# A change to a kernel

A Trainium2 kernel in raw Bass. Each change is traced through the code before it is run; then its result is given, and at the end why.

## The inputs

From the reference program:

~~~python
D_MODEL = 1024
BATCH = 1
SEQ = 1024
DEPTH = 1
HEAD_DIM = 64
N_HEADS_DIL = 8
N_HEADS_NA = 8
D_DIL = N_HEADS_DIL * HEAD_DIM
D_NA = N_HEADS_NA * HEAD_DIM
D_MIX = D_DIL + D_NA
DIL_PATTERNS = ((128, 1), (512, 4), (2048, 16))
DIL_BLOCK = 64
GRID_W = 64
NA_KH = 8
NA_KW = 16
NA_QCB = NA_KW
NA_KCB = 2 * NA_KW
D_FF = 2816
N_MOD = 9
DEEPNORM_ALPHA = (2.0 * DEPTH) ** 0.25
DEEPNORM_BETA = (8.0 * DEPTH) ** -0.25
LN_EPS = 1e-5
NEG_INF = -1e30
kernel_name = "hybrid_dilated_neighbourhood_macaron_encoder"
_drawn_inputs = setup_inputs
def setup_inputs(seed: int = 0) -> dict:
    key = jax.random.key(seed)
    ks = jax.random.split(key, 20)
    f32 = jnp.float32
    L, D = DEPTH, D_MODEL
    def nrm(k, shape, scale):
        return jax.random.normal(k, shape, f32) * scale
    x = nrm(ks[0], (BATCH, SEQ, D), 1.0)
    c = nrm(ks[1], (BATCH, D), 1.0)
    w_ada = nrm(ks[2], (L, D, N_MOD * D), D ** -0.5)
    b_ada = nrm(ks[3], (L, N_MOD * D), 0.02)
    ffn1_w_gate = nrm(ks[4], (L, D, D_FF), D ** -0.5 * DEEPNORM_BETA)
    ffn1_w_up = nrm(ks[5], (L, D, D_FF), D ** -0.5 * DEEPNORM_BETA)
    ffn1_w_down = nrm(ks[6], (L, D_FF, D), D_FF ** -0.5 * DEEPNORM_BETA)
    qk_a = nrm(ks[7], (L, D, 2 * D_DIL), D ** -0.5)
    v_a = nrm(ks[8], (L, D, D_DIL), D ** -0.5 * DEEPNORM_BETA)
    qk_b = nrm(ks[9], (L, D, 2 * D_NA), D ** -0.5)
    v_b = nrm(ks[10], (L, D, D_NA), D ** -0.5 * DEEPNORM_BETA)
    w_in = jnp.concatenate([qk_a, v_a, qk_b, v_b], axis=-1)
    rpb = nrm(ks[11], (L, N_HEADS_NA, 2 * NA_KH - 1, 2 * NA_KW - 1), 0.1)
    w_out = nrm(ks[12], (L, D_MIX, D), D_MIX ** -0.5 * DEEPNORM_BETA)
    ffn2_w_gate = nrm(ks[13], (L, D, D_FF), D ** -0.5 * DEEPNORM_BETA)
    ffn2_w_up = nrm(ks[14], (L, D, D_FF), D ** -0.5 * DEEPNORM_BETA)
    ffn2_w_down = nrm(ks[15], (L, D_FF, D), D_FF ** -0.5 * DEEPNORM_BETA)
    ln_g = 1.0 + nrm(ks[16], (L, 3, D), 0.02)
    ln_b = nrm(ks[17], (L, 3, D), 0.02)
    return {"x": x, "c": c, "w_ada": w_ada, "b_ada": b_ada,
            "ffn1_w_gate": ffn1_w_gate, "ffn1_w_up": ffn1_w_up, "ffn1_w_down": ffn1_w_down,
            "w_in": w_in, "rpb": rpb, "w_out": w_out,
            "ffn2_w_gate": ffn2_w_gate, "ffn2_w_up": ffn2_w_up, "ffn2_w_down": ffn2_w_down,
            "ln_g": ln_g, "ln_b": ln_b}
def setup_inputs(seed=0):
    import zlib
    import numpy as np
    out = dict(_drawn_inputs(seed))
    spreads = {}
    factors = {'b_ada': 8.0, 'rpb': 8.0}
    for name, (base, spread) in spreads.items():
        noise = np.random.default_rng([zlib.crc32(name.encode()), seed]).standard_normal(out[name].shape)
        drawn = base * np.exp(spread * noise) if base else spread * noise
        out[name] = __import__('jax').numpy.asarray(drawn.astype(out[name].dtype))
    for name, factor in factors.items():
        out[name] = (out[name] * factor).astype(out[name].dtype)
    return out
~~~

## The kernel

This version passes the check below. Parts that the changes do not touch are left out, as marked.

~~~python
import math
from contextlib import ExitStack
import concourse.bass as bass
import concourse.mybir as mybir
import numpy as np
F32 = mybir.dt.float32
F32R = mybir.dt.float32r
ALU = mybir.AluOpType
ACT = mybir.ActivationFunctionType
AX = mybir.AxisListType
P = 128
S = 1024
D = 1024
F = 2816
N_MOD = 9
KT = D // P
TT = S // P
NB = 512
HALVES = S // NB
# ... lines 20 to 23 left out
M_FIRST = N_MOD * D - M_LATER
ALPHA = 2.0 ** 0.25
EPS = 1e-5
HD = 64
HEADS = 8
HP = HEADS // 2
BIG = 1e30
CL = 4
CQ = P // CL
CK = S // CL
BAND = 256
BAND_W = 384
CLS_W = CK + CK - CQ
A_W = BAND_W + CLS_W
A_PAD = 2 * A_W + 256
NAT = (0, 1, TT - 2, TT - 1)
OFFS = tuple(range(HD, S - P - HD + 1, P))
A_VT = len(NAT) + len(OFFS) + 2 * CL
ROWS, COLS = 16, 64
QR, QC = 8, 16
KH, KW = 8, 16
KR, KC = 12, 32
B_K = KR * KC
CBS = COLS // QC
RBS = ROWS // QR
RC = 4
TAB_R, TAB_W = 23, 64
# ... lines 51 to 53 left out
KIND = (0, 1, 1, 2)
# ... lines 55 to 61 left out
    count = (np.abs(rel_cls) <= 64).astype(np.float64) + (rel_cls % 4 == 0)
# ... lines 63 to 65 left out
        cls = np.where(count > 0, s * 4 * np.abs(rel_cls) - np.log(np.maximum(count, 1)), BIG)
        at = (h % 2) * A_W
# ... lines 68 to 72 left out
        for cb in range(CBS):
# ... lines 74 to 85 left out
    def sb(self, name, shape, dt=F32):
        return self.stack.enter_context(self.nc.sbuf_tensor(name, shape, dt))
    def ps(self, name, shape, dt=F32):
        return self.stack.enter_context(self.nc.psum_tensor(name, shape, dt))
    def sem(self, name):
        return self.nc.alloc_semaphore(name=name)
# ... lines 92 to 95 left out
    rows = M_FIRST // P
    in_ld, w_ld = top.sem("m_in_ld"), [top.sem(f"m_w_ld{b}") for b in range(n)]
    x_ld = [top.sem(f"m_x_ld{t}") for t in range(TT)]
    b_ld, grid_ld, summed = top.sem("m_b_ld"), top.sem("m_grid_ld"), top.sem("m_summed")
# ... lines 100 to 102 left out
    zeroed, neg = top.sem("m_zeroed"), top.sem("m_neg")
# ... lines 104 to 107 left out
        grid = a.sb("m_grid", [rows, P])
# ... lines 109 to 112 left out
        raw = a.sb("m_raw", [HEADS, nr, nw])
# ... lines 114 to 210 left out
        self.count = 0
# ... lines 212 to 232 left out
        first, last = self.groups[g][0], self.groups[g][-1]
        mean, var, std, y_, a_, b_, r, nb = (self.sm[:, first:last + 1, i] for i in range(12, 20))
# ... lines 235 to 242 left out
        self.nc.scalar.activation(to, of, ACT.Identity, bias=self.sm[:, t, 19:20],
                                  scale=self.sm[:, t, 18:19]).then_inc(self.normed, 1)
class Leaving:
    ON_POOL = 2
    def __init__(self, nc, top, a, tag, acc, rows, lng, lnb, out=None):
        self.nc, self.acc, self.rows, self.lng, self.lnb, self.out = nc, acc, rows, lng, lnb, out
# ... lines 249 to 255 left out
    def store(self, sp):
        if self.out is None:
            return
        for t in range(TT):
            if t < self.ON_POOL:
                sp.wait_ge(self.shifted_p, t + 1)
            else:
                sp.wait_ge(self.shifted_v, (t + 1 if t < TT - 2 else TT) - self.ON_POOL)
            sp.dma_start(self.out[P * t:P * t + P, :], self.acc[:, t, :]).then_inc(self.stored, 16)
        sp.wait_ge(self.stored, 16 * TT)
    def affine(self, pool):
        nc, acc, rows = self.nc, self.acc, self.rows
# ... lines 268 to 287 left out
    def finish(self, dve, first=ON_POOL):
# ... lines 289 to 299 left out
def boundary_phase(nc, top, tag, acc, mod_col, ident, ut_hi, ut_lo, enter, nrm=None, store=None, prefetch=None,
                   loaded=(), split_first=None, begin=None, mods=None):
    def sem(name):
        return top.sem(f"{tag}_{name}")
    stored, scaled = sem("stored"), sem("scaled")
    ready = nrm is not None
    tr_done, hi_done, lo_done = sem("tr"), sem("hi"), sem("lo")
    mod_done = [sem("mod_v"), sem("mod_s")]
    w_hi, w_lo = sem("w_hi"), sem("w_lo")
# ... lines 309 to 311 left out
    MB = 4
# ... lines 313 to 442 left out
    def sb(self, name, shape, dt=F32):
        out = self.at(name, shape, self.end - self.base, dt)
        self.end += -(-4 * math.prod(shape[1:]) // 32) * 32
        return out
    def at(self, name, shape, offset, dt=F32):
        return self.nc.alloc_sbuf_tensor_at(name, shape, dt, offset=self.base + offset)
NU_F = 2 * PAIRS
HK = KT // 2
# ... lines 451 to 455 left out
PLAIN = 16
# ... lines 457 to 469 left out
        self.raw = m.sb(tag + "_raw", [P, 2, KT, 2 * P])
# ... lines 471 to 495 left out
        self.rows = m.at(tag + "_rows", [P, 2, D], at_h + 4 * SLOT * 6)
# ... lines 497 to 503 left out
def ffn_phase(nc, top, tag, mem, weights, j_mod, gate, resid, acc, mod_col, ident, hid, h_in, ada, lng, lnb, out,
              ready, keep):
    def sem(name):
        return top.sem(f"{tag}_{name}")
    seq = product_order()
    at = {x: PLAIN + n for n, x in enumerate(seq)}
# ... lines 510 to 514 left out
    raw, ops, sums, uh, ul, b1m, nrm = mem.raw, mem.ops, mem.sums, mem.uh, mem.ul, mem.b1m, mem.nrm
    flat = acc[:, :, :].rearrange("p t d -> p (t d)").rearrange("p (b n) -> p b n", n=NB)
# ... lines 517 to 536 left out
    tr_done, mod_done = sem("tr"), [sem("mod_v"), sem("mod_s")]
    hi0, lo0, hi_a, lo_a, hi_b, lo_b = sem("hi0"), sem("lo0"), sem("hi_a"), sem("lo_a"), sem("hi_b"), sem("lo_b")
    t_done, t_hi, t_lo = sem("t_done"), sem("t_hi"), sem("t_lo")
    s_done, w_hi, w_lo, mm = sem("s_done"), sem("w_hi"), sem("w_lo"), sem("mm")
# ... lines 541 to 547 left out
    AW = 256
# ... lines 549 to 553 left out
        a_ld, b_ld, a_st = ([sem(f"{x}{i}") for i in range(2)] for x in ("a_ld", "b_ld", "a_st"))
        a_mm, a_part, a_row = sem("a_mm"), sem("a_part"), sem("a_row")
    with ExitStack() as st:
# ... lines 557 to 561 left out
        TURN = (6, 7, 2, 5)
# ... lines 563 to 916 left out
            def out_of_banks(j, i):
                s = j % 2
                if i == 2:
                    combine(j, 0, c11, YB[s], t1_out, t_(j, 0), at[j, 2])
                if i == 3:
                    combine(j, 1, c12, ZB[s], t2_out, t_(j, 2), at[j, 3])
                if i == 7:
                    combine(j, 2, c22, XB[s], t5_out, t_(j, 1), at[j, 7])
                if i == 4 and j % 2:
                    q = j // 2
                    dve.wait_ge(mm, at[j, 4] + 1)
                    dve.wait_ge(c21_s, q)
                    dve.wait_ge(p_st[3], 16 * q)
                    nc.vector.tensor_tensor(prod(3), sil(3), ps[:, XB[s], :], ALU.mult).then_inc(pr, 1)
# ... lines 931 to 1072 left out
        def _(pe):
            def turn(y):
                if ln is not None:
                    pe.wait_ge(ln.normed, TT // 2 * (y // KT + 1))
                if y >= 4:
                    pe.wait_ge(mod_done[y % 2], (y - 4) // 2 + 1)
                k = y if y < KT else half1(y)
                for g in range(TT // 2):
                    done = nc.tensor.transpose(ps[:, TURN[y % 4], P * g:P * g + P],
                                               nrm[y // KT][:, g, P * k:P * k + P], ident[:, :])
                done.then_inc(tr_done, 1)
            def multiply(bank, o, high, low, fresh, closed):
                wh, wl = op(o)
                for k in range(HK):
                    for m, (l, r) in enumerate(((wh, high), (wh, low), (wl, high))):
                        done = nc.tensor.matmul(ps[:, bank, :], l[:, k, :], r[:, k, :],
                                                start=fresh and k == 0 and m == 0,
                                                stop=closed and k == HK - 1 and m == 2, skip_group_check=True)
                done.then_inc(mm, 1)
            def plain_product(p):
                half, kk, j, f = plain(p)
                o = p % 8
                pe.wait_ge(w_lo, o + 1)
# ... lines 1096 to 1104 left out
            def product(j, i):
                s, u = j % 2, j - 2
                pe.wait_ge(w_lo, op_at(j, i) + 1)
# ... lines 1108 to 1133 left out
            def modulate(h):
# ... lines 1135 to 1140 left out
                for j in range(4):
                    k = HK * (h % 2) + j
                    done = nc.tensor.matmul(ps[32 * j:32 * j + 1, 6 + c % 2, 0:AW], cs[:, k:k + 1], aws[h % 2][:, j, :],
                                            start=h % 2 == 0, stop=h % 2 == 1, skip_group_check=True)
                done.then_inc(a_mm, 1)
# ... lines 1146 to 1158 left out
            def bank_free(b):
                if b < 3:
                    pe.wait_ge((c21_s, c11, c12)[b], (PAIRS - 1, NU_F - 3, NU_F - 3)[b])
                elif b < 6:
                    pe.wait_ge((pr, c11, c12)[b - 3], (4 * PAIRS, NU_F - 2, NU_F - 2)[b - 3])
                else:
                    if ada is not None:
                        pe.wait_ge(a_row, ROUNDS)
            def down(n, tiles):
# ... lines 1168 to 1170 left out
                for b in [2 * t + i for t in tiles for i in range(2)]:
                    if p == 0 and g == 0:
                        bank_free(b)
                    elif p == 0:
                        pe.wait_ge(d_gated, b + 1)
                    t = b // 2
                    for c in range(2):
                        for m, (l, r) in enumerate(((mem.hdh, mem.wdh), (mem.hdh, mem.wdl), (mem.hdl, mem.wdh))):
                            done = nc.tensor.matmul(ps[:, b, :], l[n % 3][:, c, P * t:P * t + P],
# ... lines 1180 to 1182 left out
                    if n < 2 * PAIRS - LAST or n == 2 * PAIRS - 1:
                        done.then_inc(d_mm, 1)
            for n in range(2 * PAIRS - LAST):
                down(n, range(4))
            for tiles in ((0, 1), (2,), (3,)):
                for n in range(2 * PAIRS - LAST, 2 * PAIRS):
                    down(n, tiles)
def band_start(t):
    return min(max(P * t - HD, 0), S - BAND)
def value_tiles_a():
    return ([(P * n, 1) for n in NAT] + [(o, 1) for o in OFFS]
            + [(CL * P * c + r, CL) for r in range(CL) for c in range(2)])
def products(dil, half):
    out = []
    if not dil:
        for cb in range(CBS // HALVES):
            for rc in range(ROWS // RC):
                users = [(cb * RBS + rb, rc - rb) for rb in range(RBS) if 0 <= rc - rb < KR // RC]
                out.append((rc * CBS + half * CBS // HALVES + cb, users, None))
        return out
    for v, (start, step) in enumerate(value_tiles_a()):
        if step != 1:
            continue
        users = []
        for t in range(TT // HALVES):
            w0 = band_start(half * TT // HALVES + t)
            users += [(t, ch) for ch in range(BAND // P) if w0 + P * ch == start]
        if users:
            out.append((v, users, None))
    for r in range(CL):
        for c in range(CK // P):
            out.append((len(NAT) + len(OFFS) + 2 * r + c, [(t, BAND // P + c) for t in range(TT // HALVES)], r))
    return out
def load_projections(eng, raw, w_in, at, loaded):
    w_v = w_in.rearrange("(k p) n -> p k n", p=P)
    for j in range(3):
        eng.dma_start(raw[:, :, j, :], w_v[:, :, bass.ds(at + j * D // 2, P)]).then_inc(loaded, 16)
def attention_phase(nc, top, tag, w_in, w_at, w_next, y_at, ut_hi, ut_lo, scratch, ident, bias_in, tab, y_t,
                    weights, pj, begun, ahead=None):
    dil = tag == "a"
    NC = 4 if dil else 3
    W = NC * P
    HT = TT // HALVES
    NV = A_VT if dil else (ROWS // RC) * CBS
    VB = 4
# ... lines 1228 to 1332 stand in the diff
                for rr in range(QR):
                    at = (QR - 1 - rr) * TAB_W
                    pool.dma_start(runs[QC * rr:QC * rr + QC, :, 0:RUN],
# ... lines 1336 to 1347 stand in the diff
                            m = mask[:, rb * 3 + kind].rearrange("p (r w) -> p r w", w=KC)
                            b = bias[:, i, rb * 3 + kind].rearrange("p (r w) -> p r w", w=KC)
                            nc.gpsimd.tensor_tensor(b, run, m, ALU.add).then_inc(b_ready, 1)
            if ahead is not None:
# ... lines 1352 to 1441 stand in the diff
                    of = o[:, half, :].rearrange("p (t r m) -> p t r m", r=CL, m=CQ)
# ... lines 1443 to 1547 stand in the diff
                            to = to.rearrange("p (t r m) -> p t r m", r=CL, m=CQ)[:, :, cls]
                            of = pt[:, i, :, users[0][1], CQ * cls:CQ * cls + CQ]
                        else:
                            t, ch = users[0]
                            to = to[:, P * t:P * (t + len(users))]
                            of = pt[:, i, t, ch]
                            if len(users) == 2:
# ... lines 1555 to 1586 stand in the diff
            sp.dma_start(w[:, b, :], w_out[P * b:P * b + P, :]).then_inc(loaded, 16)
        sp.dma_start(gates, gate.broadcast_to([P, D])).then_inc(loaded, 16)
    def scale(pool):
        pool.wait_ge(loaded, 48)
        for b in range(2):
            nc.gpsimd.tensor_tensor(w[:, b, :], w[:, b, :], gates, ALU.mult).then_inc(scaled, 1)
    return load, scale
def output_projection_phase(nc, top, w_out, y_t, h_t, ut_hi, ut_lo, acc, w, gates, lng, lnb):
    y_ld = [top.sem(f"o_y_ld{b}") for b in range(2)]
    w_ld = [top.sem(f"o_w_ld{b}") for b in range(2)]
    h_ld, scaled = top.sem("o_h_ld"), top.sem("o_scaled")
    y_hi, y_lo, w_hi, w_lo = top.sem("o_y_hi"), top.sem("o_y_lo"), top.sem("o_w_hi"), top.sem("o_w_lo")
    mm, out = top.sem("o_mm"), top.sem("o_out")
    NT = TT * HALVES
    BANKS = 8
    with ExitStack() as st:
        a = Parts(nc, st)
        y = a.sb("o_y", [P, 2, S])
        wh = a.sb("o_wh", [P, KT, D], F32R)
        wl = a.sb("o_wl", [P, KT, D], F32R)
        ps = a.ps("o_ps", [P, BANKS, NB])
        leaving = Leaving(nc, top, a, "o", acc, a.sb("o_rows", [P, 2, D]), lng, lnb)
        block = st.enter_context(nc.Block())
        @block.sync
        def _(sp):
            for k in range(KT):
                b = k % 2
                if k >= 2:
                    sp.wait_ge(y_lo, k - 1)
                    sp.wait_ge(w_lo, k - 1)
                    sp.dma_start(w[:, b, :], w_out[P * k:P * k + P, :]).then_inc(w_ld[b], 16)
                sp.dma_start(y[:, b, :], y_t[k]).then_inc(y_ld[b], 16)
            sp.dma_start(acc[:, :, :], h_t.rearrange("(t p) d -> p t d", p=P)).then_inc(h_ld, 16)
            leaving.load(sp)
        @block.gpsimd
        def _(pool):
            for k in range(2, KT):
                pool.wait_ge(w_ld[k % 2], 16 * (k // 2))
                nc.gpsimd.tensor_tensor(w[:, k % 2, :], w[:, k % 2, :], gates, ALU.mult).then_inc(scaled, 1)
            leaving.affine(pool)
        @block.scalar
        def _(act):
            for k in range(KT):
                if k >= 2:
                    act.wait_ge(scaled, k - 1)
                nc.scalar.copy(wh[:, k, :], w[:, k % 2, :]).then_inc(w_hi, 1)
                act.wait_ge(y_ld[k % 2], 16 * (k // 2 + 1))
                nc.scalar.copy(ut_hi[:, k, :], y[:, k % 2, :]).then_inc(y_hi, 1)
            leaving.normalise(act)
        @block.vector
        def _(dve):
            for k in range(KT):
                dve.wait_ge(w_hi, k + 1)
                nc.vector.tensor_tensor(wl[:, k, :], w[:, k % 2, :], wh[:, k, :].bitcast(F32),
                                        ALU.subtract).then_inc(w_lo, 1)
                dve.wait_ge(y_hi, k + 1)
                nc.vector.tensor_tensor(ut_lo[:, k, :], y[:, k % 2, :], ut_hi[:, k, :].bitcast(F32),
                                        ALU.subtract).then_inc(y_lo, 1)
            dve.wait_ge(h_ld, 16)
            for j in range(NT):
                cols = slice(NB * (j % 2), NB * (j % 2) + NB)
                dve.wait_ge(mm, j + 1)
                nc.vector.tensor_tensor(acc[:, j // 2, cols], ps[:, j % BANKS, :], acc[:, j // 2, cols],
                                        ALU.add).then_inc(out, 1)
# ... lines 1651 to 1658 left out
        def _(pe):
            def block_of(j, k):
                t, half = j // 2, j % 2
                for n, (l, r) in enumerate(((ut_hi, wh), (ut_hi, wl), (ut_lo, wh))):
                    last = nc.tensor.matmul(ps[:, j % BANKS, :], l[:, k, P * t:P * t + P],
                                            r[:, k, NB * half:NB * half + NB],
                                            start=(k == 0 and n == 0), stop=(k == KT - 1 and n == 2))
                if k == KT - 1:
                    last.then_inc(mm, 1)
            for k in range(KT):
                pe.wait_ge(w_lo, k + 1)
# ... lines 1670 to 1676 left out
def kernel_program(nc, x, c, w_ada, b_ada, g1, u1, d1, w_in, rpb, w_out, g2, u2, d2, ln_g, ln_b,
# ... lines 1678 to 1681 left out
    y_t = nc.dram_tensor("mixed_turned", [KT, P, S], F32, kind="Internal").ap()
# ... lines 1683 to 1687 left out
        ident = top.sb("ident", [P, P])
# ... lines 1689 to 1711 left out
            ut_hi = own.sb("ut_hi", [P, KT, S], F32R)
            ut_lo = own.sb("ut_lo", [P, KT, S], F32R)
# ... lines 1714 to 1762 left out
~~~

## The check

Each version is built for the chip and then run in the instruction-level simulator with its race detector on. The run must end, and the outputs must be finite and agree with the reference within bounds. A version can fail by a data race, a semaphore race, a deadlock, NaN or inf, wrong values, a read of memory that it has not written, or a refusal by the build. The simulator fills memory that was never written with NaN and refuses most reads of bytes that still belong to an earlier tile.

## Change 1, to the kernel above

~~~diff
--- before.py
+++ after.py
@@ -1228,105 +1228,157 @@
     NVG = -(-NV // VB)
     UN = 2 * HT
     NU = HALVES * UN
+    U = HP * NU
     NPJ = 3 * HALVES
     LAG = 3
-    PROJECTED = (2, 1, 0)
+    SPREAD = 9
+    FULL = 3 * KT
+    LAST_W = HP if w_next is not None else HP - 1
     def sem(name):
         return top.sem(f"{tag}_{name}")
-    w_ld, b_ld, w_hi, w_lo = sem("w_ld"), sem("b_ld"), sem("w_hi"), sem("w_lo")
+    w_ld, b_ld, w_hi, w_lo = [sem(f"w_ld{j}") for j in range(3)], [sem(f"b_ld{i}") for i in range(2)], sem("w_hi"), sem("w_lo")
     zeroed, pj_mm, pj_v, pj_s = sem("zeroed"), sem("pj_mm"), sem("pj_v"), sem("pj_s")
     v_tr, v_out, qk, low, exped = sem("v_tr"), sem("v_out"), sem("qk"), sem("low"), sem("exped")
     rec, divided, p_tr, p_out = sem("rec"), sem("divided"), sem("p_tr"), sem("p_out")
     pv, y_out, y_st, b_ready, r_ld = sem("pv"), sem("y_out"), sem("y_st"), sem("b_ready"), sem("r_ld")
+    def outputs(p):
+        return [(j, half) for j in ((2, 1, 0) if p == 0 else (1, 0, 2)) for half in range(HALVES)]
+    def output_at(p, j, half):
+        return NPJ * p + outputs(p).index((j, half))
+    def taken(n, by_vector):
+        count = 0
+        for m in range(n + 1):
+            j, half = outputs(m // NPJ)[m % NPJ]
+            count += j == 0 or (half == 0) == by_vector
+        return count
+    def split_at(g, j):
+        return 3 * (g - 1) + ((2, 1, 0) if g == 1 else (1, 0, 2)).index(j) + 1
+    def values_due(s):
+        p, g = s // NU, s % NU - LAG - 1
+        return (p, g) if 1 <= p < HP and 0 <= g < NVG else None
+    def half_due(s):
+        h = (s - LAG) // UN - 1
+        return h if s >= LAG and (s - LAG) % UN == 0 and 0 <= h < 2 * HP else None
+    def ended_in(s):
+        p, m = s // NU, s % NU
+        if s < 0 or p + 1 >= HP:
+            return []
+        return [(p + 1, i) for i in range(NPJ) if SPREAD * m < FULL * (i + 1) <= SPREAD * (m + 1)]
+    turns = [("v", 0, g) for g in range(NVG)]
+    for s in range(U + LAG + 1):
+        if LAG <= s < U + LAG:
+            turns.append(("t", s - LAG))
+        if values_due(s):
+            turns.append(("v", *values_due(s)))
+    turn_at = {x: n for n, x in enumerate(turns)}
     with ExitStack() as st:
         a = Parts(nc, st)
         raw, wh, wl = weights
-        q = a.sb(tag + "_q", [P, 2, S])
-        kv = a.sb(tag + "_kv", [P, 2 if dil else 1, S])
+        q = a.sb(tag + "_q", [P, 2, 2, S])
+        keys = a.sb(tag + "_k", [P, 2, S])
         t_s = a.sb(tag + "_t", [P, 2, W])
         ex = a.sb(tag + "_ex", [P, 2, W])
         pn = a.sb(tag + "_pn", [P, 2, W])
         sm = a.sb(tag + "_sm", [P, 2, 4])
-        y = a.sb(tag + "_y", [P, S])
+        flat = scratch[:, :, :].rearrange("p t d -> p (t d)")
+        pt_flat = flat[:, 0:2 * HT * W].rearrange("p (h x) -> p h x", h=2)
+        pt = pt_flat.rearrange("p h (t c q) -> p h t c q", t=HT, c=NC)
+        at_v = TT * D // 2
+        vt = flat[:, at_v:at_v + NV * P].rearrange("p (v f) -> p v f", v=NV)
         if dil:
-            kc = a.sb("a_kc", [P, CL, CK])
-            bias = a.sb("a_bias", [P, A_PAD])
+            v = a.sb("a_v", [P, S])
+            kc = a.sb("a_kc", [P, 2, CL, CK])
+            bias = a.sb("a_bias", [P, 2, A_PAD])
+            y = a.sb("a_y", [P, S])[:, :]
         else:
             runs = a.sb("b_runs", [P, 2, RUN_R * TAB_W])
             mask = a.sb("b_mask", [P, RBS * 3, B_K])
             bias = a.sb("b_bias", [P, 2, RBS * 3, B_K])
-            vc = a.sb("b_vc", [P, CBS, ROWS, KC])
-        flat = scratch[:, :, :].rearrange("p t d -> p (t d)")
-        pt_flat = flat[:, 0:2 * HT * W].rearrange("p (h x) -> p h x", h=2)
-        pt = pt_flat.rearrange("p h (t c q) -> p h t c q", t=HT, c=NC)
-        vt = flat[:, TT * D // 2:TT * D // 2 + NV * P].rearrange("p (v f) -> p v f", v=NV)
+            y = flat[:, 2 * HT * W:2 * HT * W + S]
+            vc = flat[:, at_v + NV * P:at_v + NV * P + CBS * ROWS * KC].rearrange("p (b r c) -> p b r c", b=CBS, r=ROWS)
         sc = a.ps(tag + "_sc", [P, 2, NB])
         tr = a.ps(tag + "_tr", [P, 2, NB])
         o = a.ps(tag + "_o", [P, 2, NB])
         block = st.enter_context(nc.Block())
-        def project(p, j, eng):
+        def take(p, i, eng):
             on_vector = eng is nc.vector
             copy = nc.vector.tensor_copy if on_vector else nc.scalar.copy
-            i = 0 if on_vector else 1
-            for half in range(HALVES) if j == 0 else [i]:
-                eng.wait_ge(pj_mm, NPJ * p + 2 * PROJECTED.index(j) + half + 1)
-                if j == 0:
-                    rows = slice(HD * i, HD * i + HD)
-                    if dil:
-                        to = q[rows, i, NB * half:NB * half + NB].rearrange("p (t r m) -> p t r m", r=CL, m=CQ)
-                        of = pj[rows, half, :].rearrange("p (t m r) -> p t r m", r=CL, m=CQ)
-                    else:
-                        to = q[rows, i, :].rearrange("p (c b r w) -> p c b r w", c=CBS, b=RBS,
-                                                     r=QR)[:, :, half]
-                        of = pj[rows, half, :].rearrange("p (r c w) -> p c r w", r=QR, c=CBS)
-                    if on_vector:
-                        ins = nc.vector.tensor_scalar(to, of, -HD ** -0.5, None, ALU.mult)
-                    else:
-                        ins = nc.scalar.activation(to, of, ACT.Copy, scale=-HD ** -0.5)
-                elif j == 2 and not dil:
+            head = 0 if on_vector else 1
+            j, half = outputs(p)[i]
+            if j != 0 and half != head:
+                return
+            eng.wait_ge(pj_mm, NPJ * p + i + 1)
+            if j == 0:
+                rows = slice(HD * head, HD * head + HD)
+                if dil:
+                    to = q[rows, p % 2, head, NB * half:NB * half + NB].rearrange("p (t r m) -> p t r m", r=CL, m=CQ)
+                    of = pj[rows, half, :].rearrange("p (t m r) -> p t r m", r=CL, m=CQ)
+                else:
+                    to = q[rows, p % 2, head, :].rearrange("p (c b r w) -> p c b r w", c=CBS, b=RBS,
+                                                           r=QR)[:, :, half]
+                    of = pj[rows, half, :].rearrange("p (r c w) -> p c r w", r=QR, c=CBS)
+                if on_vector:
+                    ins = nc.vector.tensor_scalar(to, of, -HD ** -0.5, None, ALU.mult)
+                else:
+                    ins = nc.scalar.activation(to, of, ACT.Copy, scale=-HD ** -0.5)
+            elif j == 1:
+                if dil:
+                    m0 = CK // HALVES * half
+                    copy(kc[:, p % 2, :, m0:m0 + CK // HALVES], pj[:, half, :].rearrange("p (m r) -> p r m", r=CL))
+                ins = copy(keys[:, p % 2, NB * half:NB * half + NB], pj[:, half, :])
+            else:
+                if p >= 1:
+                    eng.wait_ge(v_tr, NVG * p)
+                if dil:
+                    ins = copy(v[:, NB * half:NB * half + NB], pj[:, half, :])
+                else:
                     for cb in range(CBS):
                         ins = copy(vc[:, cb, QR * half:QR * half + QR, :],
                                    pj[:, half, :].rearrange("p (r c) -> p r c", c=COLS)[:, :, KC0[cb]:KC0[cb] + KC])
-                else:
-                    if j == 1 and dil:
-                        m0 = CK // HALVES * half
-                        copy(kc[:, :, m0:m0 + CK // HALVES], pj[:, half, :].rearrange("p (m r) -> p r m", r=CL))
-                    ins = copy(kv[:, j - 1, NB * half:NB * half + NB], pj[:, half, :])
-                ins.then_inc(pj_v if on_vector else pj_s, 1)
-        def over_pairs(engine, pair):
-            pair(0, True, False)
-            with engine.Fori(1, HP - 1) as p:
-                pair(p, False, False)
-            pair(HP - 1, False, True)
+            ins.then_inc(pj_v if on_vector else pj_s, 1)
         @block.sync
         def _(sp):
-            def pair(p, first, last):
-                if not last or w_next is not None:
-                    if not first:
-                        sp.wait_ge(w_lo, p)
-                    load_projections(sp, raw, w_in, w_next if last else (p + 1) * P + w_at, w_ld)
-                if last and ahead is not None:
-                    sp.wait_ge(w_lo, HP - 1)
+            def load_part(g, j):
+                if g >= 2:
+                    sp.wait_ge(w_lo, split_at(g - 1, j))
+                at = w_next if g == HP else g * P + w_at
+                sp.dma_start(raw[:, :, j, :], w_in.rearrange("(k p) n -> p k n", p=P)[
+                    :, :, at + j * D // 2:at + j * D // 2 + P]).then_inc(w_ld[j], 16)
+            def load_bias(p):
+                if p >= 2:
+                    sp.wait_ge(low, NU * (p - 1))
+                sp.dma_start(bias[:, p % 2, :], bias_in[:, p, :]).then_inc(b_ld[p % 2], 16)
+            def store(p):
+                sp.wait_ge(y_out, HALVES * (p + 1))
+                sp.dma_start(y_t[p + y_at], y).then_inc(y_st, 16)
+            for j in (2, 1, 0):
+                load_part(1, j)
+            if dil:
+                load_bias(0)
+                load_bias(1)
+            else:
+                sp.dma_start(mask[:, :, :], bias_in).then_inc(b_ld[0], 16)
+            for p in range(HP):
+                if p + 2 <= LAST_W:
+                    for j in (1, 0, 2):
+                        load_part(p + 2, j)
+                if p == HP - 1 and ahead is not None:
+                    sp.wait_ge(w_lo, split_at(LAST_W, 2))
                     ahead[0](sp)
-                if dil:
-                    if not first:
-                        sp.wait_ge(low, NU * p)
-                    sp.dma_start(bias[:, :], bias_in[:, bass.ds(p, 1), :].rearrange("p o w -> p (o w)")
-                                 ).then_inc(b_ld, 16)
-                sp.wait_ge(y_out, HALVES * (p + 1))
-                sp.dma_start(y_t[bass.ds(p + y_at, 1)].rearrange("o p s -> (o p) s"), y[:, :]
-                             ).then_inc(y_st, 16)
-            if not dil:
-                sp.dma_start(mask[:, :, :], bias_in).then_inc(b_ld, 16)
-            over_pairs(sp, pair)
+                if p >= 1:
+                    store(p - 1)
+                if dil and 2 <= p + 1 < HP:
+                    load_bias(p + 1)
+            store(HP - 1)
             sp.wait_ge(y_st, 16 * HP)
         @block.gpsimd
         def _(pool):
             for i in range(2):
-                nc.gpsimd.memset(q[HD * (1 - i):HD * (2 - i), i, :], 0.0).then_inc(zeroed, 1)
+                for par in range(2):
+                    nc.gpsimd.memset(q[HD * (1 - i):HD * (2 - i), par, i, :], 0.0).then_inc(zeroed, 1)
             if dil:
                 return
-            pool.wait_ge(zeroed, 2)
+            pool.wait_ge(zeroed, 4)
             for p in range(HP):
                 if p >= 1:
                     pool.wait_ge(b_ready, 2 * RBS * 3 * p)
@@ -1336,12 +1388,12 @@
                                    tab[:, 2 * p:2 * p + 2, at:at + RUN]).then_inc(r_ld, 16)
                 pool.wait_ge(r_ld, 16 * QR * (p + 1))
                 if p == 0:
-                    pool.wait_ge(b_ld, 16)
-                else:
-                    pool.wait_ge(low, NU * p)
-                for i in range(2):
+                    pool.wait_ge(b_ld[0], 16)
+                for kind in range(3):
+                    if p >= 1:
+                        pool.wait_ge(low, NU * (p - 1) + (4, 12, 16)[kind])
                     for rb in range(RBS):
-                        for kind in range(3):
+                        for i in range(2):
                             r0, c0 = 4 - 4 * rb, QC - 8 * kind
                             run = runs[:, i, :].rearrange("p (r w) -> p r w", w=TAB_W)[
                                 :, r0:r0 + KR, c0:c0 + KC]
@@ -1352,90 +1404,106 @@
                 ahead[1](pool)
         @block.scalar
         def _(act):
-            def split(p):
-                act.wait_ge(w_ld, 48 * p)
-                act.wait_ge(pj_mm, NPJ * p)
-                nc.scalar.copy(wh[:, :, :, :], raw[:, :, :, :]).then_inc(w_hi, 1)
-            def exponential(p, m, first):
-                u, b = NU * p + m, m % 2
+            def split(g, j):
+                act.wait_ge(w_ld[j], 16 * g)
+                act.wait_ge(pj_mm, output_at(g - 1, j, 1) + 1)
+                nc.scalar.copy(wh[:, :, j, :], raw[:, :, j, :]).then_inc(w_hi, 1)
+            def exponential(u):
+                b = u % 2
                 act.wait_ge(low, u + 1)
-                if not (first and m < 2):
+                if u >= 2:
                     act.wait_ge(divided, u - 1)
                 nc.scalar.activation(ex[:, b, :], t_s[:, b, :], ACT.Exp, bias=sm[:, b, 0:1], scale=-1.0,
                                      accum_out=sm[:, b, 1:2]).then_inc(exped, 1)
-            def turned_out(p, m, first):
-                act.wait_ge(p_tr, NU * p + m + 1)
-                half, n = m // UN, m % UN
-                if n == 0 and not (first and half == 0):
-                    act.wait_ge(pv, HALVES * p + half)
-                nc.scalar.copy(pt[:, n % 2, n // 2], tr[:, n % 2, 0:W].rearrange("p (c q) -> p c q", c=NC)
-                               ).then_inc(p_out, 1)
-            def pair(p, first, last):
-                project(p, 1, act)
-                project(p, 0, act)
-                for m in range(NU + LAG):
-                    if m < NU:
-                        exponential(p, m, first)
-                    if m == UN + LAG and not (last and w_next is None):
-                        split(p + 1)
-                    if m >= LAG:
-                        turned_out(p, m - LAG, first)
-                if not last:
-                    project(p + 1, 2, act)
-            project(0, 2, act)
-            over_pairs(act, pair)
+            def turned_out(u):
+                act.wait_ge(p_tr, u + 1)
+                h, n = u // UN, u % UN
+                if n == 0 and h >= 1:
+                    act.wait_ge(pv, h)
+                nc.scalar.copy(pt[:, n % 2, n // 2],
+                               tr[:, turn_at["t", u] % 2, 0:W].rearrange("p (c q) -> p c q", c=NC)).then_inc(p_out, 1)
+            take(0, 1, act)
+            split(1, 2)
+            take(0, 3, act)
+            split(1, 1)
+            take(0, 4, act)
+            take(0, 5, act)
+            for s in range(U + LAG):
+                p, m = s // NU, s % NU
+                if s < U:
+                    exponential(s)
+                if s >= LAG:
+                    turned_out(s - LAG)
+                for g, i in ended_in(s - 1):
+                    take(g, i, act)
+                if s == 0:
+                    split(1, 0)
+                if m == 6 and p + 2 <= LAST_W:
+                    split(p + 2, 1)
+                if m == 11 and p + 2 <= LAST_W:
+                    split(p + 2, 0)
+                if m == 0 and 1 <= p and p + 1 <= LAST_W:
+                    split(p + 1, 2)
         @block.vector
         def _(dve):
-            def split(p):
-                dve.wait_ge(w_hi, p)
-                nc.vector.tensor_tensor(wl[:, :, :, :], raw[:, :, :, :], wh[:, :, :, :].bitcast(F32),
+            def split(g, j):
+                dve.wait_ge(w_hi, split_at(g, j))
+                nc.vector.tensor_tensor(wl[:, :, j, :], raw[:, :, j, :], wh[:, :, j, :].bitcast(F32),
                                         ALU.subtract).then_inc(w_lo, 1)
-            def values(p):
-                for g in range(NVG):
-                    n = min(VB, NV - VB * g)
-                    dve.wait_ge(v_tr, NVG * p + g + 1)
-                    nc.vector.tensor_copy(vt[:, VB * g:VB * g + n, :],
-                                          tr[:, g % 2, 0:P * n].rearrange("p (v f) -> p v f", v=n)
-                                          ).then_inc(v_out, 1)
-            def tile_bias(m):
+            def values(p, g):
+                n = min(VB, NV - VB * g)
+                dve.wait_ge(v_tr, NVG * p + g + 1)
+                if p >= 1:
+                    dve.wait_ge(pv, HALVES * p)
+                nc.vector.tensor_copy(vt[:, VB * g:VB * g + n, :],
+                                      tr[:, turn_at["v", p, g] % 2, 0:P * n].rearrange("p (v f) -> p v f", v=n)
+                                      ).then_inc(v_out, 1)
+            def tile_bias(u):
+                p, m = u // NU, u % NU
                 t, i = m // 2, m % 2
                 if dil:
                     band = band_start(t) - P * t + P
                     at = A_W * i + band
                     step = BAND_W + (CK - CQ) - CQ * t - band
-                    return bias[:, at:at + 2 * step].rearrange("p (a s) -> p a s", s=step)[:, :, 0:BAND]
+                    return bias[:, p % 2, at:at + 2 * step].rearrange("p (a s) -> p a s", s=step)[:, :, 0:BAND]
                 cb, rb = t // RBS, t % RBS
                 return bias[:, i, rb * 3 + KIND[cb]]
-            def step(p, m, first):
-                u, b = NU * p + m, m % 2
-                if m < NU:
-                    dve.wait_ge(qk, u + 1)
-                if m == 0 and dil:
-                    dve.wait_ge(b_ld, 16 * (p + 1))
-                if m == 0 and not dil:
-                    dve.wait_ge(b_ready, 2 * RBS * 3 * (p + 1))
-                if not (first and m < 2):
+            def lowest(u):
+                p, m, b = u // NU, u % NU, u % 2
+                dve.wait_ge(qk, u + 1)
+                if dil and m == 0:
+                    dve.wait_ge(b_ld[p % 2], 16 * (p // 2 + 1))
+                if not dil:
+                    t, i = m // 2, m % 2
+                    dve.wait_ge(b_ready, 12 * p + 4 * KIND[t // RBS] + 2 * (t % RBS) + i + 1)
+                if u >= 2:
                     dve.wait_ge(exped, u - 1)
-                if m < 2:
+            def step(u):
+                b = u % 2
+                if u < U:
+                    lowest(u)
+                if u < 2:
                     nc.vector.memset(sm[:, b, 3:4], 0.0)
                 else:
+                    dve.wait_ge(exped, u - 1)
                     nc.vector.reciprocal(sm[:, b, 2:3], sm[:, b, 1:2]).then_inc(rec, 1)
-                if m < NU:
+                if u < U:
                     of, to = sc[:, b, 0:W], t_s[:, b, :]
                     if dil:
                         of, to = (x.rearrange("p (a k) -> p a k", a=2) for x in (of, to))
-                    nc.vector.tensor_tensor_reduce(to, of, tile_bias(m), 1.0, 3e38, ALU.add, ALU.min,
+                    nc.vector.tensor_tensor_reduce(to, of, tile_bias(u), 1.0, 3e38, ALU.add, ALU.min,
                                                    sm[:, b, 0:1]).then_inc(low, 1)
-                if m < 2:
+                if u < 2:
                     return
                 dve.wait_ge(rec, u - 1)
-                if not (first and m < 4):
+                if u >= 4:
                     dve.wait_ge(p_tr, u - 3)
                 nc.vector.tensor_scalar(pn[:, b, :], ex[:, b, :], sm[:, b, 2:3], None,
                                         ALU.mult).then_inc(divided, 1)
-            def output(p, half, first):
-                dve.wait_ge(pv, HALVES * p + half + 1)
-                if half == 0 and not first:
+            def output(h):
+                p, half = h // HALVES, h % HALVES
+                dve.wait_ge(pv, h + 1)
+                if half == 0 and p >= 1:
                     dve.wait_ge(y_st, 16 * p)
                 if dil:
                     to = y[:, NB * half:NB * half + NB].rearrange("p (t m r) -> p t r m", r=CL, m=CQ)
@@ -1443,105 +1511,122 @@
                     ins = nc.vector.tensor_copy(to, of)
                 else:
                     n = CBS // HALVES
-                    to = y[:, :].rearrange("p (b r c w) -> p b r c w", b=RBS, r=QR, c=CBS)
+                    to = y.rearrange("p (b r c w) -> p b r c w", b=RBS, r=QR, c=CBS)
                     of = o[:, half, :].rearrange("p (c b r w) -> p c b r w", c=n, b=RBS, r=QR)
                     for c in range(n):
                         for b in range(RBS):
                             ins = nc.vector.tensor_copy(to[:, b, :, n * half + c], of[:, c, b])
                 ins.then_inc(y_out, 1)
-            def pair(p, first, last):
-                project(p, 1, dve)
-                values(p)
-                project(p, 0, dve)
-                for m in range(NU + 2):
-                    step(p, m, first)
-                    if m == UN + LAG and not (last and w_next is None):
-                        split(p + 1)
-                    if m == UN + LAG + 2:
-                        output(p, 0, first)
-                if not last:
-                    project(p + 1, 2, dve)
-                output(p, 1, first)
-            project(0, 2, dve)
-            over_pairs(dve, pair)
+            take(0, 0, dve)
+            split(1, 2)
+            take(0, 2, dve)
+            for g in range(NVG):
+                values(0, g)
+            split(1, 1)
+            take(0, 4, dve)
+            take(0, 5, dve)
+            for s in range(U + LAG + 2):
+                p, m = s // NU, s % NU
+                if s < U + 2:
+                    step(s)
+                for g, i in ended_in(s - 1):
+                    take(g, i, dve)
+                if s == 1:
+                    split(1, 0)
+                if m == 7 and p + 2 <= LAST_W:
+                    split(p + 2, 1)
+                if m == 12 and p + 2 <= LAST_W:
+                    split(p + 2, 0)
+                if m == 1 and 1 <= p and p + 1 <= LAST_W:
+                    split(p + 1, 2)
+                if values_due(s - 1):
+                    values(*values_due(s - 1))
+                if half_due(s - 1) is not None:
+                    output(half_due(s - 1))
         @block.tensor
         def _(pe):
-            def out_of_banks(p, n):
-                by_vector, by_scalar = (0, 1, 1, 2, 2, 3, 4)[n], (0, 0, 1, 1, 2, 3, 4)[n]
-                pe.wait_ge(pj_v, 4 * p + by_vector)
-                if not (isinstance(p, int) and p == 0 and by_scalar == 0):
-                    pe.wait_ge(pj_s, 4 * p + by_scalar)
-            def project(p, j, half, first=False):
-                x = 2 * PROJECTED.index(j) + half
-                if x == 0 and not first:
-                    pe.wait_ge(w_lo, p)
-                if not (first and x < 2):
-                    if x == 0:
-                        out_of_banks(p - 1, NPJ - 1)
-                    elif x > 1:
-                        out_of_banks(p, x - 1)
-                    else:
-                        out_of_banks(p - 1, NPJ)
-                for k in range(KT):
-                    for n, (l, r) in enumerate(((wh, ut_hi), (wh, ut_lo), (wl, ut_hi))):
-                        last = nc.tensor.matmul(pj[:, half, :], l[:, k, j, :],
-                                                r[:, k, NB * half:NB * half + NB],
-                                                start=(k == 0 and n == 0), stop=(k == KT - 1 and n == 2))
-                last.then_inc(pj_mm, 1)
-            def value_source(v):
+            def wait_taken(n):
+                pe.wait_ge(pj_v, taken(n, True))
+                if taken(n, False):
+                    pe.wait_ge(pj_s, taken(n, False))
+            def project(p, first, last):
+                for x in range(first, last):
+                    i, y_ = x // FULL, x % FULL
+                    j, half = outputs(p)[i]
+                    n = NPJ * p + i
+                    if y_ == 0:
+                        if p >= 1:
+                            pe.wait_ge(w_lo, split_at(p, j))
+                        if n >= 2:
+                            wait_taken(n - 2)
+                    k, m = y_ // 3, y_ % 3
+                    l, r = ((wh, ut_hi), (wh, ut_lo), (wl, ut_hi))[m]
+                    done = nc.tensor.matmul(pj[:, half, :], l[:, k, j, :], r[:, k, NB * half:NB * half + NB],
+                                            start=y_ == 0, stop=y_ == FULL - 1, skip_group_check=True)
+                    if y_ == FULL - 1:
+                        done.then_inc(pj_mm, 1)
+            def bank_free(use):
+                n = turn_at[use] - 2
+                if n < 0:
+                    return
+                if turns[n][0] == "v":
+                    pe.wait_ge(v_out, NVG * turns[n][1] + turns[n][2] + 1)
+                else:
+                    pe.wait_ge(p_out, turns[n][1] + 1)
+            def value_source(x):
                 if dil:
-                    start, step = value_tiles_a()[v]
-                    return kv[:, 1, start:start + step * (P - 1) + 1:step]
-                rc, cb = v // CBS, v % CBS
+                    start, step = value_tiles_a()[x]
+                    return v[:, start:start + step * (P - 1) + 1:step]
+                rc, cb = x // CBS, x % CBS
                 return vc[:, cb, RC * rc:RC * rc + RC, :].rearrange("p r c -> p (r c)")
-            def values(p, first):
-                out_of_banks(p, 2)
-                if not first:
-                    pe.wait_ge(p_out, NU * p)
-                for g in range(NVG):
-                    if g >= 2:
-                        pe.wait_ge(v_out, NVG * p + g - 1)
-                    for v in range(VB * g, min(VB * g + VB, NV)):
-                        at = P * (v - VB * g)
-                        last = nc.tensor.transpose(tr[:, g % 2, at:at + P], value_source(v), ident[:, :])
-                    last.then_inc(v_tr, 1)
-            def score(p, m, first):
-                u, b = NU * p + m, m % 2
+            def values(p, g):
+                if g == 0:
+                    wait_taken(output_at(p, 2, 1))
+                bank_free(("v", p, g))
+                for x in range(VB * g, min(VB * g + VB, NV)):
+                    at = P * (x - VB * g)
+                    last = nc.tensor.transpose(tr[:, turn_at["v", p, g] % 2, at:at + P], value_source(x), ident[:, :])
+                last.then_inc(v_tr, 1)
+            def score(u):
+                p, m, b = u // NU, u % NU, u % 2
                 t, i = m // 2, m % 2
-                if not (first and m < 2):
+                if m == 0:
+                    wait_taken(output_at(p, 0, 1))
+                if u >= 2:
                     pe.wait_ge(low, u - 1)
+                own = q[:, p % 2, i, :]
                 if dil:
                     w0 = band_start(t)
-                    nc.tensor.matmul(sc[:, b, 0:BAND], q[:, i, P * t:P * t + P], kv[:, 0, w0:w0 + BAND],
+                    nc.tensor.matmul(sc[:, b, 0:BAND], own[:, P * t:P * t + P], keys[:, p % 2, w0:w0 + BAND],
                                      start=True, stop=True, skip_group_check=True)
                     for r in range(CL):
                         last = nc.tensor.matmul(sc[CQ * r:CQ * r + CQ, b, BAND:BAND + CK],
-                                                q[:, i, P * t + CQ * r:P * t + CQ * r + CQ], kc[:, r, :],
+                                                own[:, P * t + CQ * r:P * t + CQ * r + CQ], kc[:, p % 2, r, :],
                                                 start=True, stop=True, skip_group_check=True)
                 else:
                     cb, rb = t // RBS, t % RBS
-                    grid = kv[:, 0, :].rearrange("p (r c) -> p r c", c=COLS)
-                    last = nc.tensor.matmul(sc[:, b, 0:W], q[:, i, P * t:P * t + P],
+                    grid = keys[:, p % 2, :].rearrange("p (r c) -> p r c", c=COLS)
+                    last = nc.tensor.matmul(sc[:, b, 0:W], own[:, P * t:P * t + P],
                                             grid[:, 4 * rb:4 * rb + KR, KC0[cb]:KC0[cb] + KC],
                                             start=True, stop=True)
                 last.then_inc(qk, 1)
-            def turn(p, m, first):
-                u, b = NU * p + m, m % 2
+            def turn(u):
+                b = u % 2
                 pe.wait_ge(divided, u + 1)
-                if m < 2:
-                    pe.wait_ge(v_out, NVG * (p + 1))
-                else:
-                    pe.wait_ge(p_out, u - 1)
+                bank_free(("t", u))
                 for c in range(NC):
-                    last = nc.tensor.transpose(tr[:, b, P * c:P * c + P], pn[:, b, P * c:P * c + P],
+                    last = nc.tensor.transpose(tr[:, turn_at["t", u] % 2, P * c:P * c + P], pn[:, b, P * c:P * c + P],
                                                ident[:, :])
                 last.then_inc(p_tr, 1)
-            def multiply(p, half, first):
-                pe.wait_ge(p_out, NU * p + UN * (half + 1))
-                if not first:
+            def multiply(h):
+                p, half = h // HALVES, h % HALVES
+                pe.wait_ge(p_out, UN * (h + 1))
+                if half == 0:
+                    pe.wait_ge(v_out, NVG * (p + 1))
+                if p >= 1:
                     pe.wait_ge(y_out, HALVES * (p - 1) + half + 1)
                 todo = products(dil, half)
-                for n, (v, users, cls) in enumerate(todo):
+                for n, (x, users, cls) in enumerate(todo):
                     for i in range(2):
                         to = o[HD * i:HD * i + HD, half, :]
                         if cls is not None:
@@ -1555,32 +1640,28 @@
                                 at, step = (t * NC + ch) * P, (NC - 1) * P
                                 of = pt_flat[:, i, at:at + 2 * step].rearrange(
                                     "p (a s) -> p a s", s=step)[:, :, 0:P]
-                        last = nc.tensor.matmul(to, vt[:, v, HD * i:HD * i + HD], of, start=(n == 0),
+                        last = nc.tensor.matmul(to, vt[:, x, HD * i:HD * i + HD], of, start=(n == 0),
                                                 stop=(n == len(todo) - 1), skip_group_check=True)
                 last.then_inc(pv, 1)
-            def pair(p, first, last):
-                for half in range(HALVES):
-                    project(p, 1, half)
-                values(p, first)
-                for half in range(HALVES):
-                    project(p, 0, half)
-                out_of_banks(p, NPJ)
-                for m in range(NU + LAG):
-                    if m < NU:
-                        score(p, m, first)
-                    if m >= LAG:
-                        turn(p, m - LAG, first)
-                    if NU - 1 <= m < NU - 1 + HALVES and not last:
-                        project(p + 1, 2, m - (NU - 1))
-                    if m - LAG == UN:
-                        multiply(p, 0, first)
-                multiply(p, 1, first)
             if begun:
                 pe.sem_inc(pj_mm, 1)
-            for half in [1] if begun else range(HALVES):
-                project(0, 2, half, True)
-            pe.wait_ge(zeroed, 2)
-            over_pairs(pe, pair)
+            project(0, FULL if begun else 0, 4 * FULL)
+            for g in range(NVG):
+                values(0, g)
+            project(0, 4 * FULL, 6 * FULL)
+            pe.wait_ge(zeroed, 4)
+            for s in range(U + LAG + 1):
+                p, m = s // NU, s % NU
+                if s < U:
+                    score(s)
+                if LAG <= s < U + LAG:
+                    turn(s - LAG)
+                if p + 1 < HP:
+                    project(p + 1, SPREAD * m, SPREAD * m + SPREAD)
+                if half_due(s) is not None:
+                    multiply(half_due(s))
+                if values_due(s):
+                    values(*values_due(s))
 def output_projection_ahead(nc, w_out, gate, w, gates, loaded, scaled):
     def load(sp):
         for b in range(2):
~~~

### Trace

1. Hunks in order.
 - Setup: new constants `U`, `SPREAD`, `FULL`, `LAST_W`; `w_ld` becomes three semaphores and `b_ld` two; helpers `outputs`, `taken`, `split_at`, `values_due`, `half_due`, `ended_in` and the list `turns`.
 - Buffers: `q`, `keys`, `kc` and the "a" `bias` gain a pair parity; "b" puts `y` and `vc` in `scratch`.
 - `project` becomes `take`; `Fori` over pairs becomes Python loops.
 - Sync: weights load per `j`, bias is preloaded, stores are delayed by a pair.
 - Pool: four memsets; bias order is kind, rb, i.
 - Scalar and Vector: splits per `j`, one stream over `U` units.
 - Tensor: nine projection matmuls are spread into each unit; `tr` banks follow the turn number.

2. Constants. HT=4, UN=8, NU=16, HP=4, U=64, FULL=24, NPJ=6. 9·16=144=6·24, so one pair of units covers exactly one pair's projection. For "a" NV=4+7+8=19 and NVG=5; for "b" NV=16 and NVG=4.

3. Scratch overlap in "b": `pt` takes 2·4·384=3072 floats, `y` 3072..4096, `vt` 4096..6144, `vc` 4·16·32=2048, so 6144..8192 = TT·D. In "a", `pt` is 0..4096 and `vt` 4096..6528. Nothing overlaps.

4. SBUF. "a": q 16, keys 8, t/ex/pn 12, v 4, kc 8, bias 2·1984·4 = 15.5, y 4, giving 67.5 KiB. "b": q 16, keys 8, t/ex/pn 9, mask 9, bias 18, plus `runs`. `RUN_R` is left out; 16 rows (23-8+1) would make 8 KiB and a total of 68 KiB. Printed residents: `ut_hi` and `ut_lo` 64, `scratch` 32 if it is [P,TT,D], and weights 36 if raw, wh and wl are each [P,KT,3,P]. That is about 200 KiB against the Trainium skill's roughly 208 KiB usable. Some of the remaining residents are in left-out lines, so the total cannot be closed; it stays a risk.

5. Do splits run in the order `split_at` counts? Scalar: (1,2),(1,1), then s=0 (1,0), s=6 (2,1), s=11 (2,0), s=16 (2,2), s=22 (3,1). `split_at`: 1,2,3,4,5,6,7. Vector issues the same order one unit later. It agrees.

6. Can `wh` be overwritten early? `split(2,1)` waits `pj_mm` for `output_at(1,1,1)+1` = 8. Tensor ends that output at x=48, in unit m=5 (45..54); Scalar asks at s=6. `split(2,0)` needs 10: x=96 ends in m=10, asked at s=11. `split(2,2)` needs 12: ended in m=15, asked at s=16. `wl` is written after `w_hi`, which follows those waits. Raw is reloaded after `w_lo` of the same part. The waits cover it and always point at earlier units.

7. Projection's `pj` bank. Bank `half` is always i%2, so the previous user is n-2. `taken(4,True)`=outputs 0,2,4=3; `taken(4,False)`=1,3,4=3. Vector increments for 0,2,4,5 and Scalar for 1,3,4,5, which matches `take`'s `if j != 0 and half != head`. For pair 1: output 2 starts in m=5 and needs output 0 taken (ended m=2, taken at s=3); output 3 starts m=8, output 1 taken s=6; output 4 starts m=10, output 2 taken s=8; next pair's output 1 starts m=2, output 5 taken at m=0. For j=0 the two engines read partitions 0..63 and 64..127 of one bank: different quadrants, which the Trainium skill's PSUM page permits. Interleaving accumulation with other matmuls is harmless, since `start` clears only its own bank and `pj` shares no bank with `sc`, `tr` or `o`.

8. With `begun`, Tensor adds 1 to `pj_mm` and starts at x=24, so output 1 follows; `take(0, 0, dve)` waits 1. Startup: output 2 needs Vector's take 0, output 3 Scalar's take 1; `values(0,g)` need takes 0 and 1, then Vector's copies, which come after `take(0,2)`. `split(1,1)` needs `pj_mm` 4, already issued before the values. No cycle.

9. The `tr` banks. Turns near pair p: t(16p), t(16p+1), v0, t(16p+2), v1, t(16p+3). `bank_free` waits for turn n-2: v0 on p_out 16p+1, v1 on v0's v_out, t(16p+3) on t(16p+2). Tensor's order at a unit is turn, project, multiply, values, the order in which `turns` is built. Readers use the same `turn_at`. "a" starts t(0) at turn 5, bank 1, consistently on both sides.

10. Is `vt` or `v` overwritten early? `values(p,g)` on Vector waits pv 2p. Multiply h=2p-1 is issued at s=16p+3, values at 16p+4 on Tensor and 16p+5 on Vector. The first half multiply, s=16p+11, waits `NVG*(p+1)`; the last copy is at 16p+9. `take` of j=2 waits v_tr NVG·p, issued by m=8 of the pair before. This closes.

11. `pt` and `o`. `turned_out(8h)` waits pv h; Tensor issues multiply(h-1) at that same s=8h+3 after turn(8h), and it needs only p_out 8h, from Scalar's s-1. Multiply h waits y_out h-1, covering the same bank's former user. The last one: s=67 gives h=7, and Vector's s=68 outputs it, inside `U + LAG + 2` = 69.

12. Softmax buffers. `t_s` and `sm[0]` reuse waits exped u-1; `ex` waits divided u-1; `pn` of unit u-2 waits p_tr u-3, issued in Tensor s=u-1. Turn(s-3) needs divided s-2, made in step(s-1). The tail steps 64 and 65 finish units 62 and 63.

13. Parity buffers. keys for pair p+1 is written from m=3 and q from m=8; their former readers are scores of pair p-1. Vector has already waited qk beyond that pair, and Scalar has waited low, which follows it. Zero halves of both parities are written by the four memsets and Tensor waits 4; `take` writes the other rows.

14. "b" bias. Pool's order gives number 12p+4·kind+2·rb+i+1, exactly what `lowest` waits. KIND (0,1,1,2) makes kinds end at units 4, 12, 16, the tuple Pool waits on. "a": `load_bias(2)` waits low 16 after pair 0; the per-parity `b_ld` counts 16, 32 are separated by that chain, so two increments cannot fill one wait.

15. Sync deadlock question. SP p=1: load_part(3) needs w_lo 4..6 (Vector s=17), store(0) needs y_out 2 (s=20), and output(2) waits y_st 16 at s=28. p=2: w_lo 7..9 (s=33) if loading, y_out 4 (s=36), needed at s=44; `load_bias(3)` follows, needed at s=48. p=3: `ahead` waits w_lo 9, all raw reads done; store(2) needs s=52, needed at s=60. Each stands earlier, so no cycle forms.

16. Operands. `y` is an AP in both variants, `own` slices an AP, and `v` is referenced only under `dil`. For the "a" phase LAST_W=4: part g=4 uses `w_next` and its last split is at s=48, before block end, so "b" starts with complete weights.

17. Forecast: a pass. The riskiest new access is the rewriting of `wh` per part while projections are spread over units; `act.wait_ge(pj_mm, output_at(g - 1, j, 1) + 1)` closes it. What remains is the SBUF total with its hidden residents.

Verdict before the run: it passes the check (chance of passing: 83 in 100).

### Result

The version passed the check. It also gave the right result on a Trainium2 chip.

## Why change 1 passed

A near version failed with a semaphore race:

~~~text
SemaphoreRace: DVE (I-8067) waits for semaphore $104 a_b_ld >= 16, which can be met by SP (I-7599) (incremented it to 16) and also by SP (I-7600) (incremented it to 32): on hardware the wait may pass after either.
~~~

From that version to this one:

~~~diff
--- before.py
+++ after.py
@@ -1237,5 +1237,5 @@
     def sem(name):
         return top.sem(f"{tag}_{name}")
-    w_ld, b_ld, w_hi, w_lo = [sem(f"w_ld{j}") for j in range(3)], sem("b_ld"), sem("w_hi"), sem("w_lo")
+    w_ld, b_ld, w_hi, w_lo = [sem(f"w_ld{j}") for j in range(3)], [sem(f"b_ld{i}") for i in range(2)], sem("w_hi"), sem("w_lo")
     zeroed, pj_mm, pj_v, pj_s = sem("zeroed"), sem("pj_mm"), sem("pj_v"), sem("pj_s")
     v_tr, v_out, qk, low, exped = sem("v_tr"), sem("v_out"), sem("qk"), sem("low"), sem("exped")
@@ -1348,5 +1348,5 @@
                 if p >= 2:
                     sp.wait_ge(low, NU * (p - 1))
-                sp.dma_start(bias[:, p % 2, :], bias_in[:, p, :]).then_inc(b_ld, 16)
+                sp.dma_start(bias[:, p % 2, :], bias_in[:, p, :]).then_inc(b_ld[p % 2], 16)
             def store(p):
                 sp.wait_ge(y_out, HALVES * (p + 1))
@@ -1358,5 +1358,5 @@
                 load_bias(1)
             else:
-                sp.dma_start(mask[:, :, :], bias_in).then_inc(b_ld, 16)
+                sp.dma_start(mask[:, :, :], bias_in).then_inc(b_ld[0], 16)
             for p in range(HP):
                 if p + 2 <= LAST_W:
@@ -1389,5 +1389,5 @@
                 pool.wait_ge(r_ld, 16 * QR * (p + 1))
                 if p == 0:
-                    pool.wait_ge(b_ld, 16)
+                    pool.wait_ge(b_ld[0], 16)
                 for kind in range(3):
                     if p >= 1:
@@ -1473,5 +1473,5 @@
                 dve.wait_ge(qk, u + 1)
                 if dil and m == 0:
-                    dve.wait_ge(b_ld, 16 * (p + 1))
+                    dve.wait_ge(b_ld[p % 2], 16 * (p // 2 + 1))
                 if not dil:
                     t, i = m // 2, m % 2
~~~

The easiest place to break was the preloaded bias. In the "a" phase SP issues `load_bias(0)` and `load_bias(1)` back to back, since `if p >= 2:` skips the wait for both, so two DMAs are in flight at once.

The near version gave both the one `b_ld`. Vector's wait for pair 0, `16 * (p + 1)` = 16, could then be met by either load, which is what the message says: `a_b_ld >= 16`, met by SP I-7599 and also by I-7600. The Trainium skill's DMA page gives the mechanism: increments of two in-flight DMAs on one semaphore can fill a count before the first has landed, so it advises one semaphore per in-flight slot. Wrong bias on a chip from the near version is not run.

Here `.then_inc(b_ld[p % 2], 16)` gives each slot its own count, and Vector waits `16 * (p // 2 + 1)`: 16, 16, 32, 32 for pairs 0 to 3. Loads 2 and 3 reuse a semaphore, but `sp.wait_ge(low, NU * (p - 1))` holds them for low 16 and 32. Vector makes those increments only after it has passed that slot's earlier `b_ld` wait. The same wait keeps a load from overwriting bias still in use.

The trace in hindsight. The forecast was right. Step 14 decided it: "the per-parity `b_ld` counts 16, 32 are separated by that chain, so two increments cannot fill one wait" is the reason the near version's message confirms. Step 17 ranked the `wh` rewrite as riskier; step 6's counts of 8, 10 and 12 close that one.

Step 11's "it needs only p_out 8h" is too narrow: `multiply` also waits `v_out` when `half == 0` and `y_out` when `p >= 1`, but Vector makes both in earlier units, so nothing blocks there.

Step 4 rested on left-out lines: `RUN_R` was guessed and some of the other residents are not printed; the build settles that the space suffices. Step 7's claim that `pj` shares no bank with `sc`, `tr` or `o` rested on an unprinted allocation, which the clean run supports. Step 15's `ahead` count of 9 assumes `w_next` is None there.

To carry over. When a change lets a second DMA load start before the first is waited for, check that each in-flight slot has its own semaphore, or that each wait counts all the loads in flight. Where a slot's semaphore is reused, check that its next load is held behind a count made only after the earlier wait passed, or behind the completion of the loads that wait counted.
